# A change to a kernel

A Trainium2 kernel in raw Bass. Each change is traced through the code before it is run; then its result is given, and at the end why.

## The inputs

From the reference program:

~~~python
D_MODEL = 1024
BATCH = 1
SEQ = 1024
DEPTH = 1
CHUNK = 64
QUERY_BLOCK = 128
FOX_HEAD_DIM = 64
N_FOX_HEADS = (D_MODEL // 2) // FOX_HEAD_DIM
D_FOX = N_FOX_HEADS * FOX_HEAD_DIM
GDN_HEAD_DIM = 128
N_GDN_HEADS = (D_MODEL // 2) // GDN_HEAD_DIM
D_GDN = N_GDN_HEADS * GDN_HEAD_DIM
D_MIX = D_FOX + D_GDN
CONV_K = 4
D_FF = 4 * D_MODEL
EPS = 1e-6
PROJ_SIZES = (D_FOX, D_FOX, D_FOX, N_FOX_HEADS, D_GDN, D_GDN, D_GDN, N_GDN_HEADS, N_GDN_HEADS, D_GDN)
D_PROJ = sum(PROJ_SIZES)
kernel_name = "fox_gdn_hymba_sandwich_block"
_drawn_inputs = setup_inputs
def setup_inputs(seed: int = 0) -> dict:
    key = jax.random.key(seed)
    ks = jax.random.split(key, 16)
    f32 = jnp.float32
    def gain(k, n):
        return 1.0 + 0.1 * jax.random.normal(k, (n,), f32)
    x = jax.random.normal(ks[0], (BATCH, SEQ, D_MODEL), f32)
    pre_mix_norm = gain(ks[1], D_MODEL)
    w_in = jax.random.normal(ks[2], (D_MODEL, D_PROJ), f32) * D_MODEL ** -0.5
    fox_f_bias = 3.0 + 0.5 * jax.random.normal(ks[3], (N_FOX_HEADS,), f32)
    fox_out_norm = gain(ks[4], FOX_HEAD_DIM)
    gdn_conv_w = jax.random.normal(ks[5], (CONV_K, 3 * D_GDN), f32) * CONV_K ** -0.5
    gdn_a_log = jnp.log(jax.random.uniform(ks[6], (N_GDN_HEADS,), f32, 1.0, 16.0))
    dt = jnp.exp(jax.random.uniform(ks[7], (N_GDN_HEADS,), f32, np.log(1e-3), np.log(1e-1)))
    gdn_dt_bias = dt + jnp.log(-jnp.expm1(-dt))
    gdn_out_norm = gain(ks[8], GDN_HEAD_DIM)
    w_out = jax.random.normal(ks[9], (D_MIX, D_MODEL), f32) * D_MIX ** -0.5
    post_mix_norm = gain(ks[10], D_MODEL)
    pre_mlp_norm = gain(ks[11], D_MODEL)
    w_up = jax.random.normal(ks[12], (D_MODEL, D_FF), f32) * D_MODEL ** -0.5
    w_down = jax.random.normal(ks[13], (D_FF, D_MODEL), f32) * D_FF ** -0.5
    post_mlp_norm = gain(ks[14], D_MODEL)
    return {"x": x, "pre_mix_norm": pre_mix_norm, "w_in": w_in, "fox_f_bias": fox_f_bias,
            "fox_out_norm": fox_out_norm, "gdn_conv_w": gdn_conv_w, "gdn_a_log": gdn_a_log,
            "gdn_dt_bias": gdn_dt_bias, "gdn_out_norm": gdn_out_norm, "w_out": w_out,
            "post_mix_norm": post_mix_norm, "pre_mlp_norm": pre_mlp_norm, "w_up": w_up,
            "w_down": w_down, "post_mlp_norm": post_mlp_norm}
def setup_inputs(seed=0):
    import zlib
    import numpy as np
    out = dict(_drawn_inputs(seed))
    spreads = {}
    factors = {}
    for name, (base, spread) in spreads.items():
        noise = np.random.default_rng([zlib.crc32(name.encode()), seed]).standard_normal(out[name].shape)
        drawn = base * np.exp(spread * noise) if base else spread * noise
        out[name] = __import__('jax').numpy.asarray(drawn.astype(out[name].dtype))
    for name, factor in factors.items():
        out[name] = (out[name] * factor).astype(out[name].dtype)
    return out
~~~

## The kernel

This version passes the check below. Parts that the changes do not touch are left out, as marked.

~~~python
from contextlib import ExitStack
import concourse.bass as bass
from concourse import mybir
F32 = mybir.dt.float32
F32R = mybir.dt.float32r
BF16 = mybir.dt.bfloat16
ALU = mybir.AluOpType
ACT = mybir.ActivationFunctionType
AX_X = mybir.AxisListType.X
P = 128
SEQ = 1024
D = 1024
KT = D // P
NT = SEQ // P
HALF = SEQ // 2
D_FF = 4 * D
FT = D_FF // P
CHUNK = 64
NCHUNK = SEQ // CHUNK
FOX_HEADS, FOX_DIM = 8, 64
GDN_HEADS, GDN_DIM = 4, 128
D_GDN = GDN_HEADS * GDN_DIM
D_FOX = FOX_HEADS * FOX_DIM
TAPS = 4
EPS = 1e-6
LEVELS = 6
LOWEST = -3.0e38
FQ, FK, FV, FF = 0, D_FOX, 2 * D_FOX, 3 * D_FOX
GQ = FF + FOX_HEADS
GK, GV = GQ + D_GDN, GQ + 2 * D_GDN
GB = GQ + 3 * D_GDN
GA = GB + GDN_HEADS
GZ = GA + GDN_HEADS
BLOCKS = (FV, GZ, GQ, GK, GV, FQ, FK)
NB = len(BLOCKS)
CONV_BLOCKS = (2, 3, 4)
CQ, CK, CV, CZ = range(4)
ROW_CUM, ROW_BETA, ROW_G, ROW_REST = 0, 32, 64, 96
BETA, G_SUM, G_EXP, G_REST = range(4)
IDENT, DECAY_MASK, LEVEL_MASK = 0, 1, 2
N_CONST = 2 + LEVELS
PREP = [
# ... lines 43 to 64 left out
TAIL_GEMM = (10, 11, 12, 13)
NFILL_BANKS = 6
def numbered(names):
    return {name: n + 1 for n, name in enumerate(names)}
FILLS = [s for s in PREP if s[0] not in ("gemm", "gl", "decay")]
FILL = numbered(FILLS)
ACT_READS = ("fv", "z", "knT", "qnT", "qdT", "kbT", "X", "W")
DVE_READS = ("k", "q", "v", "N", "A", "M0", "TX", "XR", "U")
# ... lines 73 to 84 left out
    elif _w in ACT_READS:
        _act.append(_s)
    elif _w in DVE_READS:
# ... lines 88 to 98 left out
ACT_PREP, DVE_PREP, POOL_PREP = numbered(_act), numbered(_dve), numbered(_pool)
NFILL, NA, ND, NP_ = len(FILLS), len(_act), len(_dve), len(_pool)
FOX_TILES = [(hh, qb) for hh in range(2) for qb in range(NT)]
FOX_CHUNKS = [(i, c) for i, (_, qb) in enumerate(FOX_TILES) for c in range(qb // 4 + 1)]
FOX_CHUNK = {c: n for n, c in enumerate(FOX_CHUNKS)}
NFT, NFC = len(FOX_TILES), len(FOX_CHUNKS)
DEAD = -1
def gemm_block(jn, b):
    return 1 + NB * jn + b
def slot_of(b):
    return b % 2
def block_before_in_slot(g, b):
    return g - 1 if b == 0 else g - 3 if b == 1 else g - 2
def loads_before(jn, b):
    return (4 * jn + b // 2 + 1) if b % 2 == 0 else (3 * jn + b // 2 + 1)
def wide(ap, n):
    return ap.unsqueeze(2).to_broadcast([ap.shape[0], ap.shape[1], n])
def stacked(ap, n):
    return ap.unsqueeze(1).to_broadcast([ap.shape[0], n, ap.shape[1]])
def build(nc, x, pre_mix_norm, w_in, fox_f_bias, fox_out_norm, gdn_conv_w, gdn_a_log,
          gdn_dt_bias, gdn_out_norm, w_out, post_mix_norm, pre_mlp_norm, w_up, w_down,
          post_mlp_norm, const_tiles, scan_keep, out, mixed, gate_dram):
    x = x.rearrange("a s d -> (a s) d")
# ... lines 122 to 125 left out
    with ExitStack() as ctx:
        def sem(name):
            return ctx.enter_context(nc.semaphore(name))
        def held(scope, name, shape, dt=F32):
            return scope.enter_context(nc.sbuf_tensor(name, shape, dt))
        ps = ctx.enter_context(nc.psum_tensor("ps", [P, 8 * 512], F32))
        def banks(first, count=1):
            return ps[:, first * 512:(first + count) * 512]
        gemm_ps = banks(0, 2)
        scan_a, scan_b, fox_s, fox_t, fox_o = banks(2), banks(3), banks(4, 2), banks(6), banks(7)
# ... lines 136 to 138 left out
        big = ctx.enter_context(ExitStack())
        big_hi = big.enter_context(nc.sbuf_tensor("big_hi", [P, KT, SEQ], F32R, side="right"))
        big_lo = big.enter_context(nc.sbuf_tensor("big_lo", [P, KT, SEQ], F32R, side="right"))
        w_raw = [held(whole, f"w_raw{s}", [P, KT, P]) for s in range(2)]
        ident = const[:, IDENT, :]
        mix = ExitStack()
        w_hi = [held(mix, f"w_hi{s}", [P, KT, P], F32R) for s in range(2)]
        w_lo = [held(mix, f"w_lo{s}", [P, KT, P], F32R) for s in range(2)]
        q_fox = held(mix, "q_fox", [P, SEQ])
        k_fox = held(mix, "k_fox", [P, SEQ])
        v_fox = held(mix, "v_fox", [P, SEQ])
        c_raw = held(mix, "c_raw", [P, 4, SEQ])
        taps_in = held(mix, "taps_in", [P, TAPS - 1 + HALF])
        zeros = held(mix, "zeros", [P, TAPS - 1])
        wait_holder = held(mix, "wait_holder", [P, 1])
        minus_half = held(mix, "minus_half", [P, 16])
        gates_all = held(mix, "gates_all", [P, 4, GDN_HEADS, NT])
        conv_all = held(mix, "conv_all", [P, TAPS * 3 * GDN_HEADS])
        fox_norm_row = held(mix, "fox_norm_row", [P, FOX_DIM])
# ... lines 158 to 176 left out
        gemm_done = sem("gemm_done")
        gemm_read = sem("gemm_read")
# ... lines 179 to 191 left out
        filled = sem("filled")
        act_prep = sem("act_prep")
        dve_prep = sem("dve_prep")
        pool_prep = sem("pool_prep")
        norm_sum = sem("norm_sum")
        half_ready = sem("half_ready")
        scan_v = sem("scan_v")
        scan_o = sem("scan_o")
        scan_s = sem("scan_s")
        v_new_ready = sem("v_new_ready")
        state_ready = sem("state_ready")
        o_read = sem("o_read")
        fox_scored = sem("fox_scored")
        fox_max = sem("fox_max")
        fox_neg_max = sem("fox_neg_max")
        fox_exp = sem("fox_exp")
        fox_turned = sem("fox_turned")
        pt_act = sem("pt_act")
        pt_dve = sem("pt_dve")
        fox_pv = sem("fox_pv")
        fox_inv = sem("fox_inv")
        fox_read = sem("fox_read")
# ... lines 214 to 248 left out
        qdT = held(mix, "qdT", [P, NT, P])
        n_low = held(mix, "n_low", [P, 2, 4, P])
        n_lev = held(mix, "n_lev", [P, 2, 4, P])
        t_inv = held(mix, "t_inv", [P, 2, 4, P])
        r_inv = held(mix, "r_inv", [P, 2, 4, P])
        xb = held(mix, "xb", [P, 2, 4, P])
        a_t = held(mix, "a_t", [P, NT, P])
        state = held(mix, "state", [P, P])
        v_new = held(mix, "v_new", [P, P])
        probs = [held(mix, f"probs{s}", [P, SEQ]) for s in range(2)]
        probs_t = [held(mix, f"probs_t{s}", [P, 4, P]) for s in range(2)]
        fox_out = held(mix, "fox_out", [P, NT, 2, FOX_DIM])
        g_head = held(mix, "g_head", [P, 4, NT])
        g_last = held(mix, "g_last", [P, NCHUNK])
        sums = held(mix, "sums", [P, 2, 4])
        means = held(mix, "means", [P, 2, 4])
        powers = held(mix, "powers", [P, 2, 4])
        row_max = held(mix, "row_max", [P, 2])
        neg_max = held(mix, "neg_max", [P, 2])
        row_sum = held(mix, "row_sum", [P, NFT])
        row_inv = held(mix, "row_inv", [P, NFT])
        tail_ss = held(mix, "tail_ss", [P, 16 + NT])
        tail_ms = held(mix, "tail_ms", [P, 16 + NT])
        tail_rs = tail_ms
        u_all = xb[:, :, :, :].rearrange("p g t d -> p (g t) d")
        w_all = t_inv[:, :, :, :].rearrange("p g t d -> p (g t) d")
        PARAM_LOADS = 10
        GATE_ROWS_DONE = 7
        def turned_gates(row):
            return banks(2, 2).rearrange("p (t r) -> p t r", r=P)[:, :, row:row + GDN_HEADS].rearrange("p t h -> p h t")
        def bank(f):
            return fill_banks[f % NFILL_BANKS]
        def bank4(f):
            return bank(f).rearrange("p (t d) -> p t d", t=4)
        def first_stage_over(eng):
            eng.wait_ge(x_lo, NT)
            eng.wait_ge(gates_ready, 5)
            eng.wait_ge(stored, 32)
        mix.close()
        late = ctx.enter_context(ExitStack())
# ... lines 289 to 339 left out
        HT = NT // 2
        STEPS = 2 * FT
        SLOT_LOADS = [loads_before(GDN_HEADS, KT - 2) + NT // 2, loads_before(GDN_HEADS, KT - 1) + NT // 2]
        W_OUT_SPLIT = gemm_block(GDN_HEADS, KT)
        def head_loop_over(eng):
            eng.wait_ge(stored, 32 + 32 * GDN_HEADS)
        def out_banks(t):
            return banks(2 * (t % 2), 2)
        def final_banks(tt):
            return banks(2 + 2 * (tt % 3), 2)
        block = ctx.enter_context(nc.Block())
        @block.sync
        def _(sp):
# ... lines 353 to 371 left out
            def load_block(jn, b, first_col):
                g = gemm_block(jn, b)
                s = slot_of(b)
                before = block_before_in_slot(g, b)
                if not isinstance(before, int) or before >= 0:
                    sp.wait_ge(w_lo_ready, before + 1)
                sp.dma_start(w_raw[s][:, :, :], w_in_k[:, :, bass.ds(first_col + BLOCKS[b], P)]).then_inc(w_loaded[s], 16)
# ... lines 379 to 422 left out
            for t in range(NT):
# ... lines 424 to 427 left out
                if t == 0:
                    sp.dma_start(post_mix_row[:, :], post_mix_norm.rearrange("(a d) -> a d", a=1).to_broadcast([P, D])).then_inc(late_loaded, 16)
                    sp.dma_start(x_new[:, :, :], x.rearrange("(t p) d -> p t d", p=P)).then_inc(late_loaded, 16)
                    sp.dma_start(pre_mlp_row[:, :], pre_mlp_norm.rearrange("(a d) -> a d", a=1).to_broadcast([P, D])).then_inc(late_loaded, 16)
            def load_up(h, f, s, wait):
                col = sp.snap(f * P) if not isinstance(f, int) else f * P
                if wait:
                    sp.wait_ge(mlp_lo, f + (h * STEPS - 1))
                sp.dma_start(w_raw[s][:, :, :], w_up_k[:, :, bass.ds(col, P)]).then_inc(w_loaded[s], 16)
            def load_down(h, f, s):
                row = sp.snap(f * P)
                sp.wait_ge(mlp_lo, f + (h * STEPS + FT - 1))
                sp.dma_start(w_raw[s][:, :, :].rearrange("p k m -> p (k m)"), w_down[bass.ds(row, P), :]).then_inc(w_loaded[s], 16)
            def store(h):
                for tt in range(HT):
                    t = h * HT + tt
                    sp.wait_ge(final_ready, t + 1)
                    sp.dma_start(out[t * P:(t + 1) * P, :], final[t % 2]).then_inc(out_stored[t % 2], 16)
            for h in range(2):
# ... lines 447 to 450 left out
                if h == 0:
                    sp.wait_ge(h2_lo_ready, NT)
                    sp.dma_start(post_mlp_row[:, :], post_mlp_norm.rearrange("(a d) -> a d", a=1).to_broadcast([P, D])).then_inc(late_loaded, 16)
                if h == 1:
                    store(0)
# ... lines 456 to 464 left out
        @block.scalar
        def _(act):
            def unit(u, jn):
                b, n = u // 2, u % 2
                if n == 0 and b + 1 < NB:
                    split_hi(jn, b + 1)
                g = gemm_block(jn, b)
                act_out = slice(n * HALF, (n + 1) * HALF)
                src = gemm_ps[:, act_out]
                if b in CONV_BLOCKS:
                    idx = 2 * CONV_BLOCKS.index(b) + n
                    if not isinstance(jn, int) or jn * 6 + idx > 0:
                        act.wait_ge(conv_step, (jn * 6 + idx) * TAPS)
                    act.wait_ge(gemm_done, g * 2 + n + 1)
                    halo = zeros[:, :] if n == 0 else taps_in[:, HALF:HALF + TAPS - 1]
                    nc.scalar.activation(taps_in[:, 0:TAPS - 1], halo, ACT.Copy).then_inc(taps_ready, 1)
                    act.wait_ge(taps_ready, jn * 6 + idx + 1)
                    nc.scalar.activation(taps_in[:, TAPS - 1:TAPS - 1 + HALF], src, ACT.Copy).then_inc(gemm_read, 1)
                else:
                    act.wait_ge(gemm_done, g * 2 + n + 1)
                    dst = {0: v_fox[:, act_out], 1: c_raw[:, CZ, act_out], 5: q_fox[:, act_out], 6: k_fox[:, act_out]}[b]
                    nc.scalar.activation(dst, src, ACT.Copy, scale=FOX_DIM ** -0.5 if b == 5 else 1.0).then_inc(gemm_read, 1)
            def split_hi(jn, b):
                g = gemm_block(jn, b)
                before = block_before_in_slot(g, b)
                act.wait_ge(w_loaded[slot_of(b)], loads_before(jn, b) * 16)
                if not isinstance(before, int) or before >= 0:
                    act.wait_ge(gemm_done, before * 2 + 2)
                nc.scalar.activation(w_hi[slot_of(b)][:, :, :], w_raw[slot_of(b)][:, :, :], ACT.Copy).then_inc(w_hi_ready, 1)
            def x_hi_part(t):
                act.wait_ge(x_turned, t + 1)
                nc.scalar.activation(big_hi[:, :, t * P:(t + 1) * P], banks(2 + 2 * (t % 2), 2).rearrange("p (k m) -> p k m", k=KT),
                                     ACT.Copy).then_inc(x_hi, 1)
            for t in range(NT):
                act.wait_ge(x_loaded[t % 4], 16 * (t // 4 + 1))
# ... lines 500 to 505 left out
            act.wait_ge(gate_w_loaded, 48)
            nc.scalar.activation(w_hi[0][:, :, :], w_raw[0][:, :, :], ACT.Copy).then_inc(w_hi_ready, 1)
            split_hi(0, 0)
            act.wait_ge(params_loaded, PARAM_LOADS * 16)
            for n in range(2):
                act.wait_ge(gemm_done, n + 1)
                nc.scalar.activation(gate_y[:, n * HALF:(n + 1) * HALF], gemm_ps[:, n * HALF:(n + 1) * HALF], ACT.Identity,
                                     bias=row_bias[:, :]).then_inc(gemm_read, 1)
            act.wait_ge(gemm_read, 2)
            nc.scalar.activation(gate_u[:, :], gate_y[:, :], ACT.Abs).then_inc(gate_act, 1)
            act.wait_ge(gate_act, 1)
# ... lines 517 to 522 left out
            for u in range(4):
                unit(u, 0)
            act.wait_ge(gates_ready, 3)
            for kind, row in ((G_EXP, ROW_G), (G_REST, ROW_REST)):
                nc.scalar.activation(gates_all[:, kind, :, :], turned_gates(row), ACT.Exp).then_inc(gates_ready, 1)
            for u in range(4, 2 * NB):
                unit(u, 0)
            def silu_all(jn):
                act.wait_ge(conv_step, jn * 6 * TAPS + 6 * TAPS)
                act.wait_ge(gemm_read, (jn * NB + 1) * 2 + 4)
                nc.scalar.activation(c_raw[:, :, :], c_raw[:, :, :], ACT.Silu).then_inc(silu_done, 1)
            silu_all(0)
            first_stage_over(act)
            def head(j, with_gemm):
                base = j * NA
                if with_gemm:
                    split_hi(j + 1, 0)
                for step in PREP:
                    what, g, lev = step
# ... lines 542 to 553 left out
                    elif what in ("k", "q"):
                        act.wait_ge(filled, j * NFILL + FILL[step])
                        if what == "k" and g == 1:
                            act.wait_ge(pool_prep, j * NP_ + POOL_PREP[("kbg", 0)])
                        dst = kn if what == "k" else qn
                        nc.scalar.activation(dst[:, :, :], bank4(FILL[step] - 1), ACT.Square).then_inc(act_prep, 1)
                    elif what in ACT_READS:
                        dst = {"fv": v_tok[:, 4 * g:4 * g + 4, :], "z": z_tok[:, 4 * g:4 * g + 4, :],
                               "knT": knT[:, :, :], "qnT": qnT[:, :, :], "kbT": kbT[:, :, :],
                               "qdT": qdT[:, 4 * g:4 * g + 4, :], "X": xb[:, g, :, :], "W": t_inv[:, g, :, :]}[what]
                        act.wait_ge(filled, j * NFILL + FILL[step])
                        if what == "X" and lev == 1:
                            act.wait_ge(stored, j * 32 + 32)
                        nc.scalar.activation(dst, bank4(FILL[step] - 1), ACT.Copy).then_inc(act_prep, 1)
                def p_chunk(i, c):
                    n = FOX_CHUNK[(i, c)]
                    if n % 2 == 1:
                        return
                    nb = min(4, FOX_TILES[i][1] + 1 - 4 * c)
                    act.wait_ge(fox_turned, j * NFC + n + 1)
                    if n >= 2:
                        act.wait_ge(fox_pv, j * NFC + n - 1)
                    nc.scalar.activation(probs_t[0][:, 0:nb, :], fox_t[:, 0:nb * P].rearrange("p (t d) -> p t d", t=nb),
                                         ACT.Copy).then_inc(pt_act, 1)
                for i in range(NCHUNK + 1):
                    if i >= 1:
                        p_chunk(i - 1, 0)
                    if i < NCHUNK:
                        nk = (FOX_TILES[i][1] + 1) * P
                        act.wait_ge(fox_neg_max, j * NFT + i + 1)
                        nc.scalar.activation(probs[i % 2][:, 0:nk], probs[i % 2][:, 0:nk], ACT.Exp, bias=neg_max[:, i % 2:i % 2 + 1],
                                             accum_out=row_sum[:, i:i + 1]).then_inc(fox_exp, 1)
                        rows, (g, tt) = slice(64 * (i % 2), 64 * (i % 2) + 64), divmod(i // 2, 4)
                        act.wait_ge(scan_o, j * NCHUNK + i + 1)
                        nc.scalar.activation(xb[rows, g, tt, :], scan_b[rows, 0:P], ACT.Copy).then_inc(o_read, 1)
                    if i >= 1 and FOX_TILES[i - 1][1] >= 4:
                        p_chunk(i - 1, 1)
                    if with_gemm and i in SEG2_GEMM:
                        unit(SEG2_GEMM[i], j + 1)
                act.wait_ge(fox_read, j * NFT + NFT + 1)
                nc.scalar.activation(probs[0][:, :], fox_out[:, :, :, :].rearrange("p t h d -> p (t h d)"), ACT.Square).then_inc(tail_square, 1)
                act.wait_ge(o_read, j * NCHUNK + NCHUNK)
                nc.scalar.activation(probs[1][:, :], u_all.rearrange("p t d -> p (t d)"), ACT.Square).then_inc(tail_square, 1)
                if with_gemm:
                    silu_all(j + 1)
                    for u in TAIL_GEMM:
                        unit(u, j + 1)
            def w_out_hi(c):
                g = gemm_block(GDN_HEADS, c)
                act.wait_ge(w_loaded[slot_of(c)], loads_before(GDN_HEADS, c) * 16)
                act.wait_ge(gemm_done, 2 * gemm_block(GDN_HEADS, 0))
                nc.scalar.activation(big_hi[:, :, c * P:(c + 1) * P], w_raw[slot_of(c)][:, :, :], ACT.Copy).then_inc(w_hi_ready, 1)
            with act.Fori(0, GDN_HEADS - 1) as j:
                head(j, True)
            head(GDN_HEADS - 1, False)
            head_loop_over(act)
            def m_hi_part(t):
                act.wait_ge(m_turned, t + 1)
                if t >= 2:
                    act.wait_ge(out_done, t - 1)
                nc.scalar.activation(m_hi[t % 2][:, :, :], fox_s.rearrange("p (k m) -> p k m", k=KT), ACT.Copy).then_inc(m_hi_ready, 1)
            def h2_hi_part(t):
                act.wait_ge(h2_turned, t + 1)
                nc.scalar.activation(h2_hi[:, :, t * P:(t + 1) * P], banks(6, 2).rearrange("p (k m) -> p k m", k=KT), ACT.Copy).then_inc(h2_hi_ready, 1)
            m_hi_part(0)
            for t in range(NT):
# ... lines 620 to 631 left out
            def up_hi(h, f, s):
                act.wait_ge(w_loaded[s], f * 8 + 16 * (h * STEPS // 2 + SLOT_LOADS[s] + 1) - 8 * s)
                if not isinstance(f, int) or h * STEPS + f >= 2:
                    act.wait_ge(mlp_done, f + (h * STEPS - 1))
                nc.scalar.activation(u_hi[s][:, :, :], w_raw[s][:, :, :], ACT.Copy).then_inc(mlp_hi, 1)
            def relu(h, f, s):
                act.wait_ge(mlp_done, f + (h * STEPS + 1))
                nc.scalar.activation(act_ff[:, bass.ds(f, 1), :].rearrange("p a t -> p (a t)"), banks(s), ACT.Relu).then_inc(relu_done, 1)
            def down_hi(h, f, s):
                up_hi(h, f + FT, s)
                act.wait_ge(square_done, f + (h * FT + 1))
                nc.scalar.activation(a_hi[s][:, :], act_ff[:, bass.ds(f, 1), :].rearrange("p a t -> p (a t)"), ACT.Copy).then_inc(act_hi, 1)
            def out_of_down(h):
                act.wait_ge(mlp_done, (h + 1) * STEPS)
                for m in range(0, KT, 2):
                    nc.scalar.activation(down_T[:, m, :], banks(m), ACT.Copy).then_inc(down_act, 1)
            def final_square(h, tts):
                for tt in tts:
                    t = h * HT + tt
                    act.wait_ge(final_turned, t + 1)
                    act.wait_ge(o_square, 2 * NT + t)
                    nc.scalar.activation(final_sq, final_banks(tt), ACT.Square, accum_out=o_ss[:, 2 * NT + t:2 * NT + t + 1]).then_inc(o_square, 1)
# ... lines 654 to 674 left out
        def _(dve):
            def split_lo(jn, b):
                g = gemm_block(jn, b)
                dve.wait_ge(w_hi_ready, g + 1)
                nc.vector.tensor_tensor(w_lo[slot_of(b)][:, :, :], w_raw[slot_of(b)][:, :, :], w_hi[slot_of(b)][:, :, :].bitcast(F32),
                                        ALU.subtract).then_inc(w_lo_ready, 1)
            def head_taps_copy(jn):
                src = conv_all[:, :].rearrange("p (t k h) -> p t k h", t=TAPS, k=3)[:, :, :, bass.ds(jn, 1)]
                nc.vector.tensor_copy(taps[:, :, :], src.rearrange("p t k h -> p t (k h)")).then_inc(head_taps, 1)
            def unit(u, jn):
                b, n = u // 2, u % 2
                if n == 0 and b + 1 < NB:
                    split_lo(jn, b + 1)
                if b not in CONV_BLOCKS:
                    return
                kind = CONV_BLOCKS.index(b)
                done = (jn * 6 + 2 * kind + n) * TAPS
                dst = c_raw[:, kind, n * HALF:(n + 1) * HALF]
                if kind == 0 and n == 0:
                    dve.wait_ge(head_taps, jn + 1)
                dve.wait_ge(gemm_read, (gemm_block(jn, b) * 2 + n) + 1)
                nc.vector.tensor_scalar(dst, taps_in[:, 0:HALF], taps[:, 0, kind:kind + 1], None, ALU.mult).then_inc(conv_step, 1)
                for tap in range(1, TAPS):
                    dve.wait_ge(conv_step, done + tap)
                    nc.vector.scalar_tensor_tensor(out=dst, in0=taps_in[:, tap:tap + HALF], scalar=taps[:, tap, kind:kind + 1],
                                                   in1=dst, op0=ALU.mult, op1=ALU.add).then_inc(conv_step, 1)
            def x_lo_part(t):
                dve.wait_ge(x_hi, t + 1)
                cols = slice(t * P, (t + 1) * P)
                nc.vector.tensor_tensor(big_lo[:, :, cols], banks(2 + 2 * (t % 2), 2).rearrange("p (k m) -> p k m", k=KT),
                                        big_hi[:, :, cols].bitcast(F32), ALU.subtract).then_inc(x_lo, 1)
            for t in range(NT):
                dve.wait_ge(x_square, t + 1)
                nc.vector.tensor_scalar(x_ms[:, t:t + 1], x_ss[:, t:t + 1], 1.0 / D, EPS, ALU.mult, ALU.add).then_inc(x_mean, 1)
                if t >= 1:
                    x_lo_part(t - 1)
# ... lines 711 to 718 left out
            dve.wait_ge(w_hi_ready, 1)
            nc.vector.tensor_tensor(w_lo[0][:, :, :], w_raw[0][:, :, :], w_hi[0][:, :, :].bitcast(F32), ALU.subtract).then_inc(w_lo_ready, 1)
            split_lo(0, 0)
            nc.vector.tensor_copy(ident_bf[:, :], ident).then_inc(dve_prep, 1)
# ... lines 723 to 730 left out
            nc.vector.scalar_tensor_tensor(out=gate_in[fox_rows, :], in0=gate_y[fox_rows, :], scalar=0.0, in1=gate_u[fox_rows, :],
                                           op0=ALU.min, op1=ALU.subtract, reverse1=True).then_inc(gate_dve, 1)
            nc.vector.scalar_tensor_tensor(out=gate_in[g_rows, :], in0=gate_y[g_rows, :], scalar=0.0, in1=gate_u[g_rows, :],
                                           op0=ALU.max, op1=ALU.add).then_inc(gate_dve, 1)
            dve.wait_ge(gate_dve, 2)
            nc.vector.tensor_scalar(gate_in[g_rows, :], gate_in[g_rows, :], row_a[g_rows, 1:2], -1.0, ALU.mult, ALU.mult).then_inc(gate_dve, 1)
# ... lines 737 to 803 left out
                def p_chunk(i, c):
                    n = FOX_CHUNK[(i, c)]
                    if n % 2 == 0:
                        return
                    nb = min(4, FOX_TILES[i][1] + 1 - 4 * c)
                    dve.wait_ge(fox_turned, j * NFC + n + 1)
                    if n >= 2:
                        dve.wait_ge(fox_pv, j * NFC + n - 1)
                    nc.vector.tensor_copy(probs_t[1][:, 0:nb, :], fox_t[:, 0:nb * P].rearrange("p (t d) -> p t d", t=nb)).then_inc(pt_dve, 1)
# ... lines 813 to 868 left out
            def w_out_lo(c):
                g = gemm_block(GDN_HEADS, c)
                dve.wait_ge(w_hi_ready, g + 1)
                cols = slice(c * P, (c + 1) * P)
                nc.vector.tensor_tensor(big_lo[:, :, cols], w_raw[slot_of(c)][:, :, :], big_hi[:, :, cols].bitcast(F32), ALU.subtract).then_inc(w_lo_ready, 1)
# ... lines 874 to 877 left out
            def m_lo_part(t):
                dve.wait_ge(m_hi_ready, t + 1)
                nc.vector.tensor_tensor(m_lo[t % 2][:, :, :], fox_s.rearrange("p (k m) -> p k m", k=KT), m_hi[t % 2][:, :, :].bitcast(F32),
                                        ALU.subtract).then_inc(m_lo_ready, 1)
            def h2_lo_part(t):
                dve.wait_ge(h2_hi_ready, t + 1)
                cols = slice(t * P, (t + 1) * P)
                nc.vector.tensor_tensor(h2_lo[:, :, cols], banks(6, 2).rearrange("p (k m) -> p k m", k=KT), h2_hi[:, :, cols].bitcast(F32),
                                        ALU.subtract).then_inc(h2_lo_ready, 1)
# ... lines 887 to 908 left out
            def up_lo(h, f, s):
                dve.wait_ge(mlp_hi, f + (h * STEPS + 1))
                nc.vector.tensor_tensor(u_lo[s][:, :, :], w_raw[s][:, :, :], u_hi[s][:, :, :].bitcast(F32), ALU.subtract).then_inc(mlp_lo, 1)
            def square(h, f, s):
                a = act_ff[:, bass.ds(f, 1), :].rearrange("p a t -> p (a t)")
                dve.wait_ge(relu_done, f + (h * FT + 1))
                nc.vector.tensor_tensor(a, a, a, ALU.mult).then_inc(square_done, 1)
            def down_lo(h, f, s):
                up_lo(h, f + FT, s)
                dve.wait_ge(act_hi, f + (h * FT + 1))
                nc.vector.tensor_tensor(a_lo[s][:, :], act_ff[:, bass.ds(f, 1), :].rearrange("p a t -> p (a t)"), a_hi[s][:, :].bitcast(F32),
                                        ALU.subtract).then_inc(act_lo, 1)
            def out_of_down(h):
                dve.wait_ge(mlp_done, (h + 1) * STEPS)
                for m in range(1, KT, 2):
                    nc.vector.tensor_copy(down_T[:, m, :], banks(m)).then_inc(down_dve, 1)
# ... lines 925 to 956 left out
        def _(pool):
# ... lines 958 to 964 left out
            for t in range(NT):
                pool.wait_ge(x_mean, t + 1)
                nc.gpsimd.tensor_tensor(x_rs[:, t:t + 1], x_ms[:, t:t + 1], minus_half[:, 0:1], ALU.pow).then_inc(x_power, 1)
            first_stage_over(pool)
            def head(j, with_gemm):
                base = j * NP_
                pool.wait_ge(head_gates, j + 1)
                for step in PREP:
                    what, g, lev = step
                    four = slice(4 * g, 4 * g + 4)
                    if what in ("k", "q"):
                        side = 0 if what == "k" else 1
                        pool.wait_ge(dve_prep, j * ND + 1 + DVE_PREP[("mean", what, g)])
                        nc.gpsimd.tensor_tensor(powers[:, side, :], means[:, side, :], minus_half[:, 0:4], ALU.pow).then_inc(pool_prep, 1)
                    elif what == "decay":
                        pool.wait_ge(act_prep, j * NA + ACT_PREP[("gl", 0, 0)])
                        nc.gpsimd.tensor_tensor(decay[:, :, :], decay[:, :, :], wide(g_head[:, G_SUM, :], P), ALU.subtract).then_inc(pool_prep, 1)
                        pool.wait_ge(pool_prep, base + POOL_PREP[("decay", 1)])
                        nc.gpsimd.tensor_tensor(decay[:, :, :], decay[:, :, :], stacked(const[:, DECAY_MASK, :], NT), ALU.add).then_inc(pool_prep, 1)
                    elif what == "knT":
                        pool.wait_ge(dve_prep, j * ND + 1 + DVE_PREP[("k", g, 0)])
                        nc.gpsimd.tensor_tensor(kd[:, four, :], kn[:, :, :], wide(g_head[:, G_REST, four], P), ALU.mult).then_inc(pool_prep, 1)
                        pool.wait_ge(filled, j * NFILL + FILL[step])
                        pool.wait_ge(pool_prep, base + POOL_PREP[("kd", g)])
                        nc.gpsimd.tensor_tensor(kn[:, :, :], kn[:, :, :], wide(g_head[:, BETA, four], P), ALU.mult).then_inc(pool_prep, 1)
                        pool.wait_ge(pool_prep, base + POOL_PREP[("kb", g)])
                        nc.gpsimd.tensor_tensor(kbg[:, g, :, :], kn[:, :, :], wide(g_head[:, G_EXP, four], P), ALU.mult).then_inc(pool_prep, 1)
                    elif what == "qnT":
                        pool.wait_ge(filled, j * NFILL + FILL[step])
                        nc.gpsimd.tensor_tensor(qn[:, :, :], qn[:, :, :], wide(g_head[:, G_EXP, four], P), ALU.mult).then_inc(pool_prep, 1)
                    elif what == "N":
                        pool.wait_ge(dve_prep, j * ND + 1 + DVE_PREP[step])
                        level(j, g, 0)
                        pool.wait_ge(pool_prep, base + POOL_PREP[("level", g, 0)])
                        nc.gpsimd.tensor_tensor(r_inv[:, g, :, :], stacked(ident, 4), n_lev[:, g, :, :], ALU.subtract).then_inc(pool_prep, 1)
                    elif what == "M0":
                        pool.wait_ge(filled, j * NFILL + FILL[step])
                        pool.wait_ge(pool_prep, base + POOL_PREP[("R0", g)])
                        level(j, g, 1)
                    elif what == "X" and lev < LEVELS - 1:
                        pool.wait_ge(filled, j * NFILL + FILL[step])
                        level(j, g, lev + 1)
                pool.wait_ge(tail_dve, j * 7 + 4)
                nc.gpsimd.tensor_tensor(tail_rs[:, 0:16], tail_ms[:, 0:16], minus_half[:, :], ALU.pow).then_inc(tail_power, 1)
                nc.gpsimd.tensor_tensor(tail_rs[:, 16:16 + NT], tail_ms[:, 16:16 + NT], minus_half[:, 0:NT], ALU.pow).then_inc(tail_power, 1)
            def level(j, g, lev):
                nc.gpsimd.tensor_tensor(n_lev[:, g, :, :], n_low[:, g, :, :], stacked(const[:, LEVEL_MASK + lev, :], 4), ALU.mult).then_inc(pool_prep, 1)
            with pool.Fori(0, GDN_HEADS - 1) as j:
                head(j, True)
            head(GDN_HEADS - 1, False)
            head_loop_over(pool)
            nc.gpsimd.memset(halves[:, :], -0.5).then_inc(half_ready, 1)
            pool.wait_ge(half_ready, 3)
            for n in range(3 * NT):
                col = (n // 2 + NT * (n % 2)) if n < 2 * NT else n
                pool.wait_ge(o_mean, n + 1)
                nc.gpsimd.tensor_tensor(o_rs[:, col:col + 1], o_ms[:, col:col + 1], halves[:, 0:1], ALU.pow).then_inc(o_power, 1)
        @block.tensor
        def _(pe):
            def unit_products(s, n):
                for k in range(KT):
                    rhs_hi = big_hi[:, k, n * HALF:(n + 1) * HALF]
                    rhs_lo = big_lo[:, k, n * HALF:(n + 1) * HALF]
                    acc = banks(n)
                    nc.tensor.matmul(acc, w_hi[s][:, k, :], rhs_hi, start=(k == 0), stop=False)
                    nc.tensor.matmul(acc, w_hi[s][:, k, :], rhs_lo, start=False, stop=False)
                    last = nc.tensor.matmul(acc, w_lo[s][:, k, :], rhs_hi, start=False, stop=(k == KT - 1))
                last.then_inc(gemm_done, 1)
            def unit(u, jn):
                b, n = u // 2, u % 2
                g = gemm_block(jn, b)
                if n == 0:
                    pe.wait_ge(w_lo_ready, g + 1)
                pe.wait_ge(gemm_read, g * 2 + n - 1)
                unit_products(slot_of(b), n)
            pe.wait_ge(params_loaded, PARAM_LOADS * 16)
            for t in range(NT):
                pe.wait_ge(x_normed, t + 1)
                if t >= 2:
                    pe.wait_ge(x_lo, t - 1)
                for k in range(KT):
                    last = nc.tensor.transpose(banks(2 + 2 * (t % 2), 2)[:, k * P:(k + 1) * P], x_n[t % 2][:, k * P:(k + 1) * P], ident)
                last.then_inc(x_turned, 1)
            pe.wait_ge(x_lo, NT)
            pe.wait_ge(w_lo_ready, 1)
            nc.tensor.transpose(fox_t[:, 0:TAPS * 3 * GDN_HEADS], conv_rows[:, :], ident[0:TAPS * 3 * GDN_HEADS, 0:TAPS * 3 * GDN_HEADS]).then_inc(gate_turned, 1)
            for n in range(2):
                unit_products(0, n)
# ... lines 1053 to 1061 left out
            def four_products(f, lhs, rhs):
                for i in range(4):
                    last = nc.tensor.matmul(bank(f)[:, i * P:(i + 1) * P], lhs(i), rhs(i), start=True, stop=True)
                last.then_inc(filled, 1)
            def four_turned(f, src):
                for i in range(4):
                    last = nc.tensor.transpose(bank(f)[:, i * P:(i + 1) * P], src(i), ident)
                last.then_inc(filled, 1)
            def head(j, with_gemm):
                pe.wait_ge(fox_read, j * NFT + 1)
                pe.wait_ge(silu_done, j + 1)
                def after_act(name):
                    pe.wait_ge(act_prep, j * NA + ACT_PREP[name])
                def after_dve(name):
                    pe.wait_ge(dve_prep, j * ND + 1 + DVE_PREP[name])
                def after_pool(name):
                    pe.wait_ge(pool_prep, j * NP_ + POOL_PREP[name])
# ... lines 1079 to 1137 left out
                def turn(i, c):
                    n = FOX_CHUNK[(i, c)]
                    if n >= 1:
                        pe.wait_ge(*((pt_act, j * (NFC // 2) + (n - 1) // 2 + 1) if n % 2 == 1 else (pt_dve, j * (NFC // 2) + n // 2)))
                    for kb in range(4 * c, min(4 * c + 4, FOX_TILES[i][1] + 1)):
                        last = nc.tensor.transpose(fox_t[:, (kb - 4 * c) * P:(kb - 4 * c + 1) * P], probs[i % 2][:, kb * P:(kb + 1) * P], ident)
                    last.then_inc(fox_turned, 1)
                def times_v(i, c):
                    n, (hh, qb) = FOX_CHUNK[(i, c)], FOX_TILES[i]
                    pe.wait_ge(*((pt_act, j * (NFC // 2) + n // 2 + 1) if n % 2 == 0 else (pt_dve, j * (NFC // 2) + n // 2 + 1)))
                    if c == 0:
                        pe.wait_ge(fox_read, j * NFT + i + 1)
                    for kb in range(4 * c, min(4 * c + 4, qb + 1)):
                        last = nc.tensor.matmul(fox_o[:, 0:FOX_DIM], probs_t[n % 2][:, kb - 4 * c, :], v_tok[:, kb, hh * FOX_DIM:(hh + 1) * FOX_DIM],
                                                start=(kb == 0), stop=(kb == qb))
                    last.then_inc(fox_pv, 1)
                for i in range(NCHUNK + 1):
                    if i < NCHUNK:
                        half = 64 * (i % 2)
                        rows, (g, tt) = slice(half, half + 64), divmod(i // 2, 4)
                        toks = slice(half, half + 64)
                        pe.wait_ge(state_ready, j * (NCHUNK + 1) + i + 1)
                        nc.tensor.matmul(scan_a[rows, 0:P], t_inv[:, g, tt, toks], state[:, :], start=True, stop=True).then_inc(scan_v, 1)
                        if i >= 2:
                            pe.wait_ge(o_read, j * NCHUNK + i - 1)
                        nc.tensor.matmul(scan_b[rows, 0:P], qdT[:, i // 2, toks], state[:, :], start=True, stop=False)
                        hh, qb = FOX_TILES[i]
                        hr = slice(hh * FOX_DIM, (hh + 1) * FOX_DIM)
                        if i == 0:
                            pe.wait_ge(gemm_read, gemm_block(j, NB - 1) * 2 + 2)
                        else:
                            pe.wait_ge(fox_max, j * NFT + i + 1)
                        nk = (qb + 1) * P
                        for c in range(0, nk, 512):
                            ce = min(c + 512, nk)
                            nc.tensor.matmul(fox_s[:, c:ce], q_fox[hr, qb * P:(qb + 1) * P], k_fox[hr, c:ce], start=True, stop=True)
                        nc.tensor.matmul(fox_s[:, qb * P:nk], ident_bf[:, :], causal_bf[:, :], start=False, stop=True,
                                         skip_group_check=True).then_inc(fox_scored, 1)
                    if i >= 1:
                        pe.wait_ge(fox_exp, j * NFT + i)
                        turn(i - 1, 0)
                    if i < NCHUNK:
                        pe.wait_ge(v_new_ready, j * NCHUNK + i + 1)
                        nc.tensor.matmul(scan_a[:, P:2 * P], kd[rows, i // 2, :], v_new[rows, :], start=True, stop=True).then_inc(scan_s, 1)
                        nc.tensor.matmul(scan_b[rows, 0:P], a_t[rows, i // 2, toks], v_new[rows, :], start=False, stop=True).then_inc(scan_o, 1)
                    if i >= 1:
                        if FOX_TILES[i - 1][1] >= 4:
# ... lines 1185 to 1198 left out
            def turn_mixed(t):
                pe.wait_ge(w_loaded[t % 2], 16 * (SLOT_LOADS[t % 2] - NT // 2 + t // 2 + 1))
                if t >= 1:
                    pe.wait_ge(m_lo_ready, t)
                for k in range(KT):
                    last = nc.tensor.transpose(fox_s[:, k * P:(k + 1) * P], w_raw[t % 2][:, k, :], ident)
                last.then_inc(m_turned, 1)
            def turn_h2(t):
                pe.wait_ge(h2_normed, t + 1)
                if t >= 1:
                    pe.wait_ge(h2_lo_ready, t)
                for k in range(KT):
                    last = nc.tensor.transpose(banks(6, 2)[:, k * P:(k + 1) * P], y_buf[t % 2][:, k * P:(k + 1) * P], ident)
                last.then_inc(h2_turned, 1)
# ... lines 1213 to 1230 left out
            def up(h, f, s, wait):
                pe.wait_ge(mlp_lo, f + (h * STEPS + 1))
                if wait:
                    pe.wait_ge(relu_done, f + (h * FT - 1))
                toks = slice(h * HALF, (h + 1) * HALF)
                for k in range(KT):
                    nc.tensor.matmul(banks(s), u_hi[s][:, k, :], h2_hi[:, k, toks], start=(k == 0), stop=False)
                    nc.tensor.matmul(banks(s), u_hi[s][:, k, :], h2_lo[:, k, toks], start=False, stop=False)
                    last = nc.tensor.matmul(banks(s), u_lo[s][:, k, :], h2_hi[:, k, toks], start=False, stop=(k == KT - 1))
                last.then_inc(mlp_done, 1)
            def down(h, f, s, first, final_step):
                pe.wait_ge(act_lo, f + (h * FT + 1))
                for m in range(KT):
                    nc.tensor.matmul(banks(m), u_hi[s][:, m, :], a_hi[s][:, :], start=first, stop=False)
                    nc.tensor.matmul(banks(m), u_hi[s][:, m, :], a_lo[s][:, :], start=False, stop=False)
                    last = nc.tensor.matmul(banks(m), u_lo[s][:, m, :], a_hi[s][:, :], start=False, stop=final_step)
                last.then_inc(mlp_done, 1)
            def turn_final(h, tts):
                pe.wait_ge(down_act, (h + 1) * KT // 2)
                pe.wait_ge(down_dve, (h + 1) * KT // 2)
                for tt in tts:
                    if tt >= 3:
                        pe.wait_ge(final_step, h * HT + tt - 2)
                    for m in range(KT):
                        last = nc.tensor.transpose(final_banks(tt)[:, m * P:(m + 1) * P], down_T[:, m, tt * P:(tt + 1) * P], ident)
                    last.then_inc(final_turned, 1)
# ... lines 1257 to 1282 left out
_INS = ['x', 'pre_mix_norm', 'w_in', 'fox_f_bias', 'fox_out_norm', 'gdn_conv_w', 'gdn_a_log', 'gdn_dt_bias', 'gdn_out_norm',
        'w_out', 'post_mix_norm', 'pre_mlp_norm', 'w_up', 'w_down', 'post_mlp_norm']
_OUTS = [((1, SEQ, D), 'float32')]
# ... lines 1286 to 1299 left out
def kernel(**inputs):
# ... lines 1301 to 1308 left out
    for name, a in given.items():
        arrays[f"in_{name}_dram"] = a
        args.append(nc.dram_tensor(f"in_{name}_dram", a.shape, _mybir.dt.from_np(a.dtype), kind="ExternalInput").ap())
    for i, (shape, dtype) in enumerate(_OUTS):
        dt = _mybir.dt.from_np(_np.dtype(dtype))
        args.append(nc.dram_tensor(f"out_{i}_dram", shape, dt, kind="ExternalOutput").ap())
    args.append(nc.dram_tensor("mixed", (SEQ, P + D), F32, kind="Internal").ap())
    args.append(nc.dram_tensor("gate_dram", (FOX_HEADS + GDN_HEADS, SEQ), F32, kind="Internal").ap())
# ... lines 1317 to 1321 left out
~~~

## The check

Each version is built for the chip and then run in the instruction-level simulator with its race detector on. The run must end, and the outputs must be finite and agree with the reference within bounds. A version can fail by a data race, a semaphore race, a deadlock, NaN or inf, wrong values, a read of memory that it has not written, or a refusal by the build. The simulator fills memory that was never written with NaN and refuses most reads of bytes that still belong to an earlier tile.

## Change 1, to the kernel above

~~~diff
--- before.py
+++ after.py
@@ -109,6 +109,9 @@
     return b % 2
 def block_before_in_slot(g, b):
     return g - 1 if b == 0 else g - 3 if b == 1 else g - 2
+READS = 2 * (NB - 1)
+def reads_done(jn, b, n):
+    return (jn * READS + 2 * b) + (n + 3)
 def loads_before(jn, b):
     return (4 * jn + b // 2 + 1) if b % 2 == 0 else (3 * jn + b // 2 + 1)
 def wide(ap, n):
@@ -145,7 +148,7 @@
         w_hi = [held(mix, f"w_hi{s}", [P, KT, P], F32R) for s in range(2)]
         w_lo = [held(mix, f"w_lo{s}", [P, KT, P], F32R) for s in range(2)]
         q_fox = held(mix, "q_fox", [P, SEQ])
-        k_fox = held(mix, "k_fox", [P, SEQ])
+        k_split = [held(mix, f"k_split{hh}", [P, SEQ], F32R) for hh in range(2)]
         v_fox = held(mix, "v_fox", [P, SEQ])
         c_raw = held(mix, "c_raw", [P, 4, SEQ])
         taps_in = held(mix, "taps_in", [P, TAPS - 1 + HALF])
@@ -201,6 +204,10 @@
         v_new_ready = sem("v_new_ready")
         state_ready = sem("state_ready")
         o_read = sem("o_read")
+        k_hi_ready = sem("k_hi_ready")
+        k_lo_ready = sem("k_lo_ready")
+        q_hi_ready = sem("q_hi_ready")
+        q_ready = sem("q_ready")
         fox_scored = sem("fox_scored")
         fox_max = sem("fox_max")
         fox_neg_max = sem("fox_neg_max")
@@ -255,7 +262,9 @@
         a_t = held(mix, "a_t", [P, NT, P])
         state = held(mix, "state", [P, P])
         v_new = held(mix, "v_new", [P, P])
-        probs = [held(mix, f"probs{s}", [P, SEQ]) for s in range(2)]
+        q_hi = [held(mix, f"q_hi{s}", [P, P], F32R) for s in range(2)]
+        q_lo = [held(mix, f"q_lo{s}", [P, P], F32R) for s in range(2)]
+        probs = [m.rearrange("p g t d -> p (g t d)") for m in (n_low[:, :, :, :], n_lev[:, :, :, :])]
         probs_t = [held(mix, f"probs_t{s}", [P, 4, P]) for s in range(2)]
         fox_out = held(mix, "fox_out", [P, NT, 2, FOX_DIM])
         g_head = held(mix, "g_head", [P, 4, NT])
@@ -276,6 +285,8 @@
         GATE_ROWS_DONE = 7
         def turned_gates(row):
             return banks(2, 2).rearrange("p (t r) -> p t r", r=P)[:, :, row:row + GDN_HEADS].rearrange("p t h -> p h t")
+        def head_rows(hh):
+            return slice(hh * FOX_DIM, (hh + 1) * FOX_DIM)
         def bank(f):
             return fill_banks[f % NFILL_BANKS]
         def bank4(f):
@@ -471,6 +482,14 @@
                 g = gemm_block(jn, b)
                 act_out = slice(n * HALF, (n + 1) * HALF)
                 src = gemm_ps[:, act_out]
+                if b == NB - 1:
+                    act.wait_ge(gemm_done, g * 2 + n + 1)
+                    for hh in range(2):
+                        hr = head_rows(hh)
+                        nc.scalar.activation(k_split[hh][hr, act_out], src[hr, :], ACT.Copy).then_inc(k_hi_ready, 1)
+                    return
+                if u == 0 and (not isinstance(jn, int) or jn > 0):
+                    act.wait_ge(k_lo_ready, jn * 4)
                 if b in CONV_BLOCKS:
                     idx = 2 * CONV_BLOCKS.index(b) + n
                     if not isinstance(jn, int) or jn * 6 + idx > 0:
@@ -482,7 +501,7 @@
                     nc.scalar.activation(taps_in[:, TAPS - 1:TAPS - 1 + HALF], src, ACT.Copy).then_inc(gemm_read, 1)
                 else:
                     act.wait_ge(gemm_done, g * 2 + n + 1)
-                    dst = {0: v_fox[:, act_out], 1: c_raw[:, CZ, act_out], 5: q_fox[:, act_out], 6: k_fox[:, act_out]}[b]
+                    dst = {0: v_fox[:, act_out], 1: c_raw[:, CZ, act_out], 5: q_fox[:, act_out]}[b]
                     nc.scalar.activation(dst, src, ACT.Copy, scale=FOX_DIM ** -0.5 if b == 5 else 1.0).then_inc(gemm_read, 1)
             def split_hi(jn, b):
                 g = gemm_block(jn, b)
@@ -529,7 +548,7 @@
                 unit(u, 0)
             def silu_all(jn):
                 act.wait_ge(conv_step, jn * 6 * TAPS + 6 * TAPS)
-                act.wait_ge(gemm_read, (jn * NB + 1) * 2 + 4)
+                act.wait_ge(gemm_read, reads_done(jn, 1, 1))
                 nc.scalar.activation(c_raw[:, :, :], c_raw[:, :, :], ACT.Silu).then_inc(silu_done, 1)
             silu_all(0)
             first_stage_over(act)
@@ -575,7 +594,16 @@
                         act.wait_ge(fox_pv, j * NFC + n - 1)
                     nc.scalar.activation(probs_t[0][:, 0:nb, :], fox_t[:, 0:nb * P].rearrange("p (t d) -> p t d", t=nb),
                                          ACT.Copy).then_inc(pt_act, 1)
+                def queries_hi(i):
+                    hh, qb = FOX_TILES[i]
+                    if i >= 2:
+                        act.wait_ge(fox_scored, j * NFT + i - 1)
+                    for rows in (head_rows(hh), head_rows(1 - hh)):
+                        nc.scalar.activation(q_hi[i % 2][rows, :], q_fox[head_rows(hh), qb * P:(qb + 1) * P], ACT.Copy).then_inc(q_hi_ready, 1)
+                queries_hi(0)
                 for i in range(NCHUNK + 1):
+                    if i + 1 < NCHUNK:
+                        queries_hi(i + 1)
                     if i >= 1:
                         p_chunk(i - 1, 0)
                     if i < NCHUNK:
@@ -685,6 +713,14 @@
                 b, n = u // 2, u % 2
                 if n == 0 and b + 1 < NB:
                     split_lo(jn, b + 1)
+                if b == NB - 1:
+                    cols = slice(n * HALF, (n + 1) * HALF)
+                    for hh in range(2):
+                        hr, other = head_rows(hh), head_rows(1 - hh)
+                        dve.wait_ge(k_hi_ready, (jn * 4 + 2 * n) + hh + 1)
+                        step = nc.vector.tensor_tensor(k_split[hh][other, cols], gemm_ps[hr, cols], k_split[hh][hr, cols].bitcast(F32), ALU.subtract)
+                        step.then_inc(k_lo_ready, 1)
+                    return
                 if b not in CONV_BLOCKS:
                     return
                 kind = CONV_BLOCKS.index(b)
@@ -692,7 +728,7 @@
                 dst = c_raw[:, kind, n * HALF:(n + 1) * HALF]
                 if kind == 0 and n == 0:
                     dve.wait_ge(head_taps, jn + 1)
-                dve.wait_ge(gemm_read, (gemm_block(jn, b) * 2 + n) + 1)
+                dve.wait_ge(gemm_read, reads_done(jn, b, n))
                 nc.vector.tensor_scalar(dst, taps_in[:, 0:HALF], taps[:, 0, kind:kind + 1], None, ALU.mult).then_inc(conv_step, 1)
                 for tap in range(1, TAPS):
                     dve.wait_ge(conv_step, done + tap)
@@ -1004,6 +1040,13 @@
                     elif what == "X" and lev < LEVELS - 1:
                         pool.wait_ge(filled, j * NFILL + FILL[step])
                         level(j, g, lev + 1)
+                for i, (hh, qb) in enumerate(FOX_TILES):
+                    hr = head_rows(hh)
+                    pool.wait_ge(q_hi_ready, (j * NFT + i) * 2 + 2)
+                    if i >= 2:
+                        pool.wait_ge(fox_scored, j * NFT + i - 1)
+                    nc.gpsimd.tensor_tensor(q_lo[i % 2][hr, :], q_fox[hr, qb * P:(qb + 1) * P], q_hi[i % 2][hr, :].bitcast(F32),
+                                            ALU.subtract).then_inc(q_ready, 1)
                 pool.wait_ge(tail_dve, j * 7 + 4)
                 nc.gpsimd.tensor_tensor(tail_rs[:, 0:16], tail_ms[:, 0:16], minus_half[:, :], ALU.pow).then_inc(tail_power, 1)
                 nc.gpsimd.tensor_tensor(tail_rs[:, 16:16 + NT], tail_ms[:, 16:16 + NT], minus_half[:, 0:NT], ALU.pow).then_inc(tail_power, 1)
@@ -1030,12 +1073,19 @@
                     nc.tensor.matmul(acc, w_hi[s][:, k, :], rhs_lo, start=False, stop=False)
                     last = nc.tensor.matmul(acc, w_lo[s][:, k, :], rhs_hi, start=False, stop=(k == KT - 1))
                 last.then_inc(gemm_done, 1)
+            def half_block_out(jn, b, n):
+                if b > 0:
+                    pe.wait_ge(gemm_read, reads_done(jn, b - 1, n))
+                elif isinstance(jn, int) and jn == 0:
+                    pe.wait_ge(gemm_read, n + 1)
+                else:
+                    pe.wait_ge(k_lo_ready, jn * 4 - 2 + 2 * n)
             def unit(u, jn):
                 b, n = u // 2, u % 2
                 g = gemm_block(jn, b)
                 if n == 0:
                     pe.wait_ge(w_lo_ready, g + 1)
-                pe.wait_ge(gemm_read, g * 2 + n - 1)
+                half_block_out(jn, b, n)
                 unit_products(slot_of(b), n)
             pe.wait_ge(params_loaded, PARAM_LOADS * 16)
             for t in range(NT):
@@ -1162,15 +1212,17 @@
                             pe.wait_ge(o_read, j * NCHUNK + i - 1)
                         nc.tensor.matmul(scan_b[rows, 0:P], qdT[:, i // 2, toks], state[:, :], start=True, stop=False)
                         hh, qb = FOX_TILES[i]
-                        hr = slice(hh * FOX_DIM, (hh + 1) * FOX_DIM)
+                        hr = head_rows(hh)
+                        pe.wait_ge(q_ready, j * NFT + i + 1)
                         if i == 0:
-                            pe.wait_ge(gemm_read, gemm_block(j, NB - 1) * 2 + 2)
+                            pe.wait_ge(k_lo_ready, j * 4 + 4)
                         else:
                             pe.wait_ge(fox_max, j * NFT + i + 1)
                         nk = (qb + 1) * P
                         for c in range(0, nk, 512):
                             ce = min(c + 512, nk)
-                            nc.tensor.matmul(fox_s[:, c:ce], q_fox[hr, qb * P:(qb + 1) * P], k_fox[hr, c:ce], start=True, stop=True)
+                            nc.tensor.matmul(fox_s[:, c:ce], q_hi[i % 2][:, :], k_split[hh][:, c:ce], start=True, stop=False)
+                            nc.tensor.matmul(fox_s[:, c:ce], q_lo[i % 2][hr, :], k_split[hh][hr, c:ce], start=False, stop=True)
                         nc.tensor.matmul(fox_s[:, qb * P:nk], ident_bf[:, :], causal_bf[:, :], start=False, stop=True,
                                          skip_group_check=True).then_inc(fox_scored, 1)
                     if i >= 1:
~~~

### Trace

1. The hunks, in order.
- `READS = 12` and `reads_done(jn, b, n)` are new.
- `k_fox` becomes `k_split[0..1]`, F32R [P, SEQ].
- Four semaphores are added: `k_hi_ready`, `k_lo_ready`, `q_hi_ready`, `q_ready`.
- `q_hi` and `q_lo` (two slots each, F32R [P, P]) are added; `probs` becomes views of `n_low` and `n_lev`.
- `head_rows` is added.
- ACT `unit`: block 6 writes `k_split[hh][hr]` and no longer raises `gemm_read`; u == 0 waits `k_lo_ready`.
- `silu_all` and the DVE conv waits use `reads_done`.
- ACT gains `queries_hi`. DVE gains the low part of k. Pool gains the low part of q.
- PE gains `half_block_out`, a `q_ready` wait and a two-matmul score in banks 4 and 5.

2. `gemm_read` arithmetic. The two gate reads give 2. Each head then adds 12, blocks 0 to 5. After half (b, n) of head jn the count is 2 + 12jn + 2b + n + 1, which is `reads_done`. Silu in head 0 waits reads_done(0,1,1) = 6, so v_fox and z are complete. Conv block 2, n=0, head 1 waits 12+4+3 = 19; its increment is the 19th. These agree.

3. PE bank reuse. Block b > 0 waits reads_done(jn, b-1, n), the read of the same bank's earlier tenant. For b=6, n=1, head 0 that is 14, the last increment of the head. For b=0, head 0 the wait is n+1, the gate reads. For head 1, b=0 it is `k_lo_ready` 2 (n=0) and 4 (n=1). DVE raises it after each of two reads per half, in order, so bank n is free, and the ACT reads precede those DVE reads through `k_hi_ready`. Could a left-out line still wait for a `gemm_read` value on the 14-per-head scale? Places for it (1053-1061, 1079-1137 and 1213-1230 among them) are not printed, so nothing is concluded. The printed waits are all converted.

4. k split, head 0, n=0. ACT waits gemm_done g*2+1, writes rows 0-63 of `k_split[0]` and raises to 1, then rows 64-127 of `k_split[1]`, to 2. DVE at hh=0 waits 1, reads PSUM rows 0-63 and writes rows 64-127 of `k_split[0]`. At hh=1 it waits 2 and writes rows 0-63 of `k_split[1]`. For n=1 the waits are 3 and 4. All 128 rows and 1024 columns of both tiles get written.

5. Does DVE reading bank 0 rows 0-63 while ACT reads rows 64-127 collide? The Trainium skill's page on PSUM says that different quadrants of one bank may be accessed together. The printed scan has the same overlap: at i=1 PE writes `scan_b` rows 64-127 without awaiting ACT's read of rows 0-63. The hh=1 read by DVE may overlap ACT's n=1 read, which is another bank. No conflict.

6. Operands of that subtract: one PSUM input and one SBUF input, both from partition 0 or 64, with the output at the other. That gives one PSUM tensor input and 64 partitions from a quadrant boundary. ACT writes into `q_hi` move 64 rows in the same way. Pool touches SBUF only, and its two inputs share `hr`.

7. Does DVE call `unit` for u = 12 and 13? Its callers are left out. ACT calls 12 and 13 through `range(4, 2 * NB)` and `TAIL_GEMM`; the DVE loops are not printed and no fault can be put there.

8. Overwriting k and q for the next head. Units 10 to 13 of head j+1 run on ACT after `act.wait_ge(fox_read, j * NFT + NFT + 1)`. That is past tile 15's product with v, so past its scores and past the q_lo that fed them. DVE's k write follows `k_hi_ready`. Both are ordered.

9. ACT reads its own `q_fox` in `queries_hi(0)`. Is the write complete? For later heads the write is in the previous tail, and ACT's preparation copies follow it; PE consumes such copies and returns `filled`, for which ACT waits. In head 0 silu follows the write, PE waits `silu_done`, and ACT waits PE's `filled`. The write has landed.

10. q slots. `queries_hi(2)` waits fox_scored 1, which is tile 0, and that includes Pool's read of q_hi[0] because PE waited `q_ready` 1. Tile 15 waits 14, which is tile 13. Pool's q_lo has the same wait. Tiles 0 and 1 of the next head: ACT has passed `fox_read`, Pool has passed `tail_dve` and the new `q_hi_ready`. `q_hi_ready` for tile i is (16j+i)*2+2, two per tile from one engine. PE reads q_hi behind `q_ready`, which Pool raises only after both halves.

11. Deadlock? In iteration i ACT waits for tile i-1's score before `queries_hi(i+1)`, but it has already run Exp of tile i-1, which needed that score. Pool enters its tile loop after its levels, and the printed lines give it nothing else to serve during the scan. PE at i=0 needs `q_ready` 16j+1 and `k_lo_ready` 4j+4, the latter raised, for later heads, in the previous tail. PE unit 0 of head j+1 needs k_lo 4(j+1)-2, already present, and ACT's u == 0 wait of 4(j+1) is met too. No cycle appears.

12. `probs` over `n_low` and `n_lev`. Each is [P, 2, 4, 128], so 1024 fp32 per partition, the right size. Could a probs write meet Pool still reading n_low, or PE still reading n_lev? The score feeds the probs, and PE issues it after `q_ready`, which Pool raises after its last `level`. PE's own preparation products precede the score in its queue, and the Trainium skill's TensorE page says matmuls complete in program order.

13. Next head in those buffers. ACT's Square writes both probs at the tail. Pool waits tail_dve 7j+4 and then DVE's N step before writing n_lev. The n_low write and the tail reductions of DVE are left out, but `tail_square` gates the latter.

14. Score values. `q_hi` holds hi in both halves and `k_split[hh]` holds hi and lo, so K=128 gives q_hi(k_hi+k_lo). The second matmul adds q_lo k_hi from rows hr. Only lo times lo is dropped, as in the other products. Each bank starts with start=True, c=0 in bank 4 and c=512 in bank 5. The mask follows with start=False. The K=64 and K=128 mix in one bank existed with `ident_bf`. q_lo's unwritten rows are never read.

15. Space: k +4 KiB, q +2 KiB, probs -8 KiB. It shrinks.

16. Weighing: no fault follows from the printed lines. The riskiest access is `probs` in `n_low`/`n_lev`; `pe.wait_ge(q_ready, j * NFT + i + 1)` closes it against Pool. The remaining risk lies in unseen waits and the unseen DVE callers. The forecast is a pass.

Verdict before the run: it passes the check (chance of passing: 80 in 100).

### Result

The version passed the check.

## Why change 1 passed

A near version failed with a data race:

~~~text
RaceCondition: Serialization hazard (Pool instruction with Q7 core 4 writing SBUF partitions 64-79 then Pool instruction with Q7 core 0 writing SBUF partitions 64-79): the earlier instruction is Pool instruction #47 and engine Pool is only synchronized with Pool instructions through #46 when the current instruction issues; two Q7 cores both reading, or both writing, the same 16 SBUF partitions at the same time can corrupt data and hang the Pool engine (seen on trn2 hardware). Make the Pool engine wait for the earlier instruction's completion before it issues the current one.
Earlier instruction:
[cut]
~~~

From that version to this one:

~~~diff
--- before.py
+++ after.py
@@ -595,5 +595,14 @@
                     nc.scalar.activation(probs_t[0][:, 0:nb, :], fox_t[:, 0:nb * P].rearrange("p (t d) -> p t d", t=nb),
                                          ACT.Copy).then_inc(pt_act, 1)
+                def queries_hi(i):
+                    hh, qb = FOX_TILES[i]
+                    if i >= 2:
+                        act.wait_ge(fox_scored, j * NFT + i - 1)
+                    for rows in (head_rows(hh), head_rows(1 - hh)):
+                        nc.scalar.activation(q_hi[i % 2][rows, :], q_fox[head_rows(hh), qb * P:(qb + 1) * P], ACT.Copy).then_inc(q_hi_ready, 1)
+                queries_hi(0)
                 for i in range(NCHUNK + 1):
+                    if i + 1 < NCHUNK:
+                        queries_hi(i + 1)
                     if i >= 1:
                         p_chunk(i - 1, 0)
@@ -1032,14 +1041,11 @@
                         pool.wait_ge(filled, j * NFILL + FILL[step])
                         level(j, g, lev + 1)
-                pool.wait_ge(gemm_read, reads_done(j, NB - 2, 1))
                 for i, (hh, qb) in enumerate(FOX_TILES):
-                    hr, other = head_rows(hh), head_rows(1 - hh)
-                    q_tile = q_fox[hr, qb * P:(qb + 1) * P]
+                    hr = head_rows(hh)
+                    pool.wait_ge(q_hi_ready, (j * NFT + i) * 2 + 2)
                     if i >= 2:
                         pool.wait_ge(fox_scored, j * NFT + i - 1)
-                    nc.gpsimd.tensor_tensor(q_hi[i % 2][hr, :], q_tile, zeros[hr, 0:1].to_broadcast([FOX_DIM, P]), ALU.add).then_inc(q_hi_ready, 1)
-                    nc.gpsimd.tensor_tensor(q_hi[i % 2][other, :], q_tile, zeros[hr, 0:1].to_broadcast([FOX_DIM, P]), ALU.add).then_inc(q_hi_ready, 1)
-                    pool.wait_ge(q_hi_ready, (j * NFT + i) * 2 + 1)
-                    nc.gpsimd.tensor_tensor(q_lo[i % 2][hr, :], q_tile, q_hi[i % 2][hr, :].bitcast(F32), ALU.subtract).then_inc(q_ready, 1)
+                    nc.gpsimd.tensor_tensor(q_lo[i % 2][hr, :], q_fox[hr, qb * P:(qb + 1) * P], q_hi[i % 2][hr, :].bitcast(F32),
+                                            ALU.subtract).then_inc(q_ready, 1)
                 pool.wait_ge(tail_dve, j * 7 + 4)
                 nc.gpsimd.tensor_tensor(tail_rs[:, 0:16], tail_ms[:, 0:16], minus_half[:, :], ALU.pow).then_inc(tail_power, 1)
~~~

The weak place is Pool writing a tile that starts at partition 64. The message states the rule: two Q7 cores must not both write the same 16 partitions unless Pool has waited for the earlier instruction. Cores count from the operand's start, so a full-width write puts core 4 on 64-79, while a write starting at 64 puts core 0 there.

In the near version tile 0 issued `q_hi[i % 2][other, :]` on Pool, with `other` = 64-127. Its `pool.wait_ge(gemm_read, reads_done(j, NB - 2, 1))` awaits ACT, not Pool's own last instruction. The message does not name the pair; likely #47 is the last full-width `level` write and the later one is this copy.

Now `queries_hi` writes both halves on ACT. Pool's only tile write is `q_lo[i % 2][hr, :]`, and for tiles 0 to 7 it starts at 0, the same core map as full width. The first start at 64 is tile 8. By then `pool.wait_ge(fox_scored, j * NFT + i - 1)` has awaited tile 6's score, which PE issued behind `q_ready` of tile 6. That Pool completion follows every `level`, and tile 7, possibly still in flight, covers only 0-63. The return to full width after tile 15 waits on `tail_dve`; the DVE lines that raise it are left out.

The trace in hindsight. The forecast was right. Steps 2, 3, 10 and 12 carried it: `gemm_read` at 12 per head, `k_lo_ready` 2 and 4 for head 1, the q slots, and `q_ready` behind the last `level`. The trace did not ask which Q7 core serves which partitions; step 6 looked only at memory and shared `hr` on Pool, though step 10's `fox_scored` wait is the line that also protects tile 8. Steps 3, 7 and 13 rested in part on left-out lines: other `gemm_read` waits, the DVE callers of units 12 and 13, and the tail and `n_low` writes. The simulator pass settles those for the simulator; a chip was not run.

To carry over. When Pool instructions of different start partitions follow one another, work out which Q7 core touches each 16 partitions in both, and wherever different cores both read or both write them, find a wait or an explicit drain that covers the earlier Pool instruction's completion.
